# A change to a kernel

A Trainium2 kernel in Tile for eight cores. Each change is traced through the code before it is run; then its result is given, and at the end why.

## The inputs

From the reference program:

~~~python
D_MODEL = 1024
BATCH = 1
SEQ = 1024
DEPTH = 1
N_HEADS_A = 4
HEAD_QK = 64
HEAD_V = 2 * HEAD_QK
ATTN_WIDTH = N_HEADS_A * HEAD_V
Q_BLOCK = 128
CONV_WIDTH = 512
CONV_KERNEL = 31
Q_COLS = N_HEADS_A * 2 * HEAD_QK
K_COLS = N_HEADS_A * 2 * HEAD_QK
V_COLS = ATTN_WIDTH
GLU_COLS = 2 * CONV_WIDTH
GATE_COLS = 2 * D_MODEL
IN_COLS = Q_COLS + K_COLS + V_COLS + GLU_COLS + GATE_COLS
D_FF = ((8 * D_MODEL + 3 * 256 - 1) // (3 * 256)) * 256
N_BUCKETS = 32
MAX_EXACT = 16
MAX_DISTANCE = 128
EPS = 1e-6
NEG_INF = -1e30
kernel_name = 'hybrid_diffattn_conformer_adaln_block'
_first_inputs = setup_float32
_narrow_inputs = setup_float32
~~~

The reference program's inputs, by name, type and shape, before any split over the cores:

~~~text
x: bfloat16 [1, 1024, 1024]
c: bfloat16 [1, 1024]
w_ada: bfloat16 [1, 1024, 6144]
b_ada: bfloat16 [1, 6144]
norm1_g: bfloat16 [1, 1024]
norm2_g: bfloat16 [1, 1024]
final_g: bfloat16 [1024]
w_in: bfloat16 [1, 1024, 4608]
lambda_q1: bfloat16 [1, 64]
lambda_k1: bfloat16 [1, 64]
lambda_q2: bfloat16 [1, 64]
lambda_k2: bfloat16 [1, 64]
rel_bias: bfloat16 [32, 4]
attn_sub_g: bfloat16 [1, 128]
w_o_attn: bfloat16 [1, 512, 1024]
conv_w: bfloat16 [1, 31, 512]
conv_b: bfloat16 [1, 512]
conv_ln_g: bfloat16 [1, 512]
conv_ln_b: bfloat16 [1, 512]
w_o_conv: bfloat16 [1, 512, 1024]
b_o_conv: bfloat16 [1, 1024]
w_out: bfloat16 [1, 1024, 1024]
w_ffn_in: bfloat16 [1, 1024, 5632]
w_ffn_out: bfloat16 [1, 2816, 1024]
~~~

## The kernel

This version passes the check below.

~~~python
import math
import ml_dtypes
import numpy as np
import concourse.bass as bass
from concourse import mybir
BF = mybir.dt.bfloat16
F32 = mybir.dt.float32
HF = mybir.dt.float16
ACT = mybir.ActivationFunctionType
OP = mybir.AluOpType
EPS = 1e-6
GROUPS = [list(range(8))]
WIN = 1152
def input_shard_spec():
    return {}
def _onehot():
    i = np.arange(2048)
    d = 1023 - i
    n = np.maximum(d, 0)
    nf = np.maximum(n, 1).astype(np.float32)
    large = 16 + (np.log(nf / np.float32(16)) / np.float32(math.log(8.0)) * np.float32(16)).astype(np.int32)
    large = np.minimum(large, 31)
    b = np.where(n < 16, n, large)
    b = np.where(d < 0, 32, b)
    oh = np.zeros((33, 2048), np.float32)
    oh[b, i] = 1.0
    return oh.astype(ml_dtypes.bfloat16)
def kernel(tc, ins, outs):
    nc = tc.nc
    out = outs[0]
    V, S, T, G, SP = nc.vector, nc.scalar, nc.tensor, nc.gpsimd, nc.sync
    eye = np.eye(128, dtype=np.float32)
    ident_d = nc.inline_tensor(eye.astype(ml_dtypes.bfloat16), name="identc")
    oh_d = nc.inline_tensor(_onehot(), name="onehotc")
    hm_d = nc.inline_tensor(np.array([[0.0]] + [[1.0]] * 7, np.float32), name="hmaskc")
    tv_d = nc.dram_tensor("tvec", [4, WIN], BF)
    x2d = ins["x"][0]
    wada = ins["w_ada"][0].rearrange("(k p) n -> p k n", p=128)
    win = ins["w_in"][0].rearrange("(k p) n -> p k n", p=128)
    wfi_d = ins["w_ffn_in"][0].rearrange("(k p) n -> p k n", p=128)
    wfo_d = ins["w_ffn_out"][0].rearrange("(k p) n -> p k n", p=128)
    pid = SP.partition_id()
    with (
        tc.sbuf_pool(name="const", bufs=1) as cp,
        tc.sbuf_pool(name="wts", bufs=16) as wp,
        tc.sbuf_pool(name="work", bufs=1) as sp,
        tc.sbuf_pool(name="att", bufs=2) as ap_,
        tc.psum_pool(name="ps", bufs=4) as pp,
        tc.psum_pool(name="pss", bufs=2) as ps2,
        tc.manual_schedule(),
    ):
        def after(a, b):
            tc.add_manual_dep(a.ins, b.ins.name, mybir.DependencyInfo(mybir.DependencyClass.Sync, mybir.DependencyReason.DATA), reason="order of the loads")
        bulk = []
        def throttle(d, depth=2):
            bulk.append(d)
            if len(bulk) > depth:
                after(d, bulk[-1 - depth])
            return d
        def mm():
            return pp.tile([128, 512], F32, name="mm")
        def big():
            return ps2.tile([128, 1024], F32, name="big")
        def slot(shape, dt_):
            return wp.tile(shape, dt_, name="w", tag="w")
        def wload(src):
            t = slot([128, 8, 512], BF)
            throttle(SP.dma_start(t[:], src))
            return t
        cT = cp.tile([128, 8], BF, name="cT")
        S.dma_start(cT[:], ins["c"][0].rearrange("(k p) -> p k", p=128), allow_slow_non_contiguous=True)
        ident = cp.tile([128, 128], BF, name="ident")
        S.dma_start(ident[:], ident_d[:])
        prm = cp.tile([33, 128], BF, name="prm")
        cw = cp.tile([31, 512], BF, name="cw")
        G.dma_start(cw[:], ins["conv_w"][0])
        relb = cp.tile([33, 4], BF, name="relb")
        V.memset(relb[:], -1e30)
        G.dma_start(relb[0:32, :], ins["rel_bias"][:, :])
        for r0, nme, n in ((0, "norm1_g", 8), (8, "norm2_g", 8), (16, "conv_ln_g", 4), (20, "conv_ln_b", 4), (24, "attn_sub_g", 1), (25, "b_o_conv", 8)):
            G.dma_start(prm[r0:r0 + n, :], ins[nme][0].rearrange("(k p) -> k p", p=128))
        wa1 = slot([128, 8, 256], BF)
        SP.dma_start(wa1[:], wada[:, :, bass.ds(pid * 256, 256)])
        b6 = cp.tile([6, 128], BF, name="b6")
        SP.dma_start(b6[0:2, :], ins["b_ada"][0:1, bass.ds(pid * 256, 256)].rearrange("o (k p) -> (o k) p", p=128))
        SP.dma_start(b6[2:6, :], ins["b_ada"][0:1, bass.ds(pid * 512 + 2048, 512)].rearrange("o (k p) -> (o k) p", p=128))
        xs = sp.tile([128, 1024], BF, name="xs")
        SP.dma_start(xs[:], x2d[bass.ds(pid * 128, 128), :])
        xh = sp.tile([32, 1024], BF, name="xh", tag="yT")
        SP.dma_start(xh[:], x2d[bass.ds(((pid + 7) % 8) * 128 + 96, 32), :])
        oh = sp.tile([33, WIN], BF, name="oh", tag="G12")
        SP.dma_start(oh[:], oh_d[:, bass.ds((7 - pid) * 128, WIN)])
        hmask = cp.tile([128, 1], F32, name="hmask")
        SP.dma_start(hmask[:], hm_d[bass.ds(pid, 1), :].partition_broadcast(128))
        wk = slot([128, 8, 512], BF)
        SP.dma_start(wk[:, :, 0:256], win[:, :, 512:768])
        mhalf = cp.tile([128, 4], F32, name="mhalf")
        V.memset(mhalf[:], -0.5)
        ones_f = cp.tile([1, 128], F32, name="ones_f")
        V.memset(ones_f[:], 1.0)
        ones_row = cp.tile([1, 128], BF, name="ones_row")
        V.memset(ones_row[:], 1.0)
        ss = sp.tile([128, 2], F32, name="ss")
        V.memset(ss[:], 1.0)
        hz = cp.tile([128, 512], BF, name="hz")
        V.memset(hz[:], 0.0)
        def heat(n):
            p = mm()
            for _ in range(n):
                T.matmul(p[:], hz[:, 0:128], hz[:], start=True, stop=True)
        heat(9)
        warm = cp.tile([128, 1], F32, name="warm")
        S.activation(warm[:], mhalf[:, 0:1], ACT.Tanh)
        def rsq(t, n):
            return G.tensor_tensor(t, t, mhalf[0:t.shape[0], 0:n], OP.pow)
        th = cp.tile([128, 8], F32, name="th")
        S.activation(th[:], cT[:], ACT.Tanh, scale=0.5)
        cact = cp.tile([128, 8], HF, name="cact")
        V.scalar_tensor_tensor(cact[:], th[:], 1.0, cT[:], OP.add, OP.mult)
        fliph = cp.tile([128, 128], HF, name="fliph")
        V.tensor_copy(fliph[:, ::-1], ident[:])
        identh = cp.tile([128, 128], HF, name="identh")
        V.tensor_copy(identh[:], ident[:])
        cwT = cp.tile([128, 4, 31], F32, name="cwT")
        pcw = pp.tile([128, 4, 32], BF, name="mm", tag="mm")
        for c in range(4):
            T.transpose(pcw[:, c, 0:31], cw[:, c * 128:(c + 1) * 128], ident[0:31, 0:31])
        V.tensor_scalar(cwT[:], pcw[:, :, 0:31], 0.5, None, OP.mult)
        diag = [slot([128, 31, 128], BF) for c in range(4)]
        todo = [(c, j) for c in range(4) for j in range(31)]
        def fill(nv, na):
            for i in range(max(nv, na)):
                if i < nv and todo:
                    c, j = todo.pop(0)
                    V.tensor_scalar(diag[c][:, j, :], ident[:], cwT[:, c, j:j + 1], None, OP.mult)
                if i < na and todo:
                    c, j = todo.pop(0)
                    S.activation(diag[c][:, j, :], ident[:], ACT.Copy, scale=cwT[:, c, j:j + 1])
        fill(6, 0)
        ac1 = cp.tile([128, 8, 2], F32, name="ac1")
        ac2 = cp.tile([128, 8, 4], F32, name="ac2")
        pb6 = pp.tile([128, 6], BF, name="mm", tag="mm")
        T.transpose(pb6[:], b6[:], ident[0:6, 0:6])
        bcol = cp.tile([128, 6], F32, name="bcol")
        V.tensor_copy(bcol[:], pb6[:])
        def ada_mm(w, n, off):
            ps = mm()
            for b in range(n):
                for k in range(8):
                    T.matmul(ps[:, b:b + 1], w[:, k, b * 128:(b + 1) * 128], cact[:, k:k + 1], start=(k == 0), stop=(k == 7))
            cols = sp.tile([128, n], F32, name="cols%d" % n)
            done = V.scalar_tensor_tensor(cols[:], ps[:, 0:n], 0.5, bcol[:, off:off + n], OP.mult, OP.add)
            return cols, done
        def bcast(dst, src, n=1):
            with tc.collective(replica_groups=GROUPS, shared_outs=[dst[:]], sems=1) as cc:
                inc = cc.remote_dma_broadcast_einops(dst[:], src[:], remote_sem=cc.sems[0], repeat="R p f -> S p R f")
                cc.wait_inc(cc.sems[0], inc, acquire=[dst[:]])
        sqj = sp.tile([128, 1024], BF, name="sqj")
        cols1, ada_done = ada_mm(wa1, 2, 0)
        fill(5, 0)
        S.activation(sqj[:], xs[:], ACT.Square, scale=1.0 / 32, accum_out=ss[:, 0:1])
        S.activation(sqj[0:32, :], xh[:], ACT.Square, scale=1.0 / 32, accum_out=ss[0:32, 1:2])
        V.tensor_scalar(ss[:, 0:1], ss[:, 0:1], EPS, None, OP.add)
        fill(4, 0)
        V.tensor_scalar(ss[:, 1:2], ss[:, 1:2], EPS, None, OP.add)
        with tc.collective(replica_groups=GROUPS, shared_outs=[ac1[:]], sems=1) as cc:
            inc = cc.remote_dma_broadcast_einops(ac1[:], cols1[:], remote_sem=cc.sems[0], repeat="R p f -> S p R f")
            gate_in = rsq(ss[:, 0:1], 1)
            rsq(ss[:, 1:2], 1)
            cc.wait_inc(cc.sems[0], inc, acquire=[ac1[:]])
        cbr = cp.tile([1, 512], BF, name="cbr")
        after(SP.dma_start(cbr[:], ins["conv_b"][:, :]), gate_in)
        SP.dma_start(wk[:, :, 256:512], win[:, :, 768:1024])
        wv = slot([128, 8, 512], BF)
        SP.dma_start(wv[:], win[:, :, 1024:1536])
        wq = slot([128, 8, 512], BF)
        SP.dma_start(wq[:], win[:, :, 0:512])
        wug = slot([128, 8, 512], BF)
        SP.dma_start(wug[:], win[:, :, 2048:2560])
        lam4 = cp.tile([1, 4, 64], BF, name="lam4")
        for i, nme in enumerate(["lambda_q1", "lambda_k1", "lambda_q2", "lambda_k2"]):
            SP.dma_start(lam4[:, i, :], ins[nme][0:1, :])
        wul = slot([128, 8, 512], BF)
        bulk.append(SP.dma_start(wul[:], win[:, :, 1536:2048]))
        dgx = sp.tile([128, 128], HF, name="dgx", tag="dgx")
        V.tensor_scalar(dgx[:], ident[:], ss[:, 0:1], None, OP.mult)
        dgh = sp.tile([32, 32], HF, name="dgh")
        V.tensor_scalar(dgh[:], ident[0:32, 0:32], ss[0:32, 1:2], None, OP.mult)
        pprm = pp.tile([128, 33], BF, name="mm", tag="mm")
        T.transpose(pprm[:], prm[:], ident[0:33, 0:33])
        pcol = cp.tile([128, 33], F32, name="pcol")
        V.tensor_copy(pcol[:], pprm[:])
        g1c, g2c = pcol[:, 0:8], pcol[:, 8:16]
        lnc = cp.tile([128, 8], F32, name="lnc")
        V.tensor_scalar(lnc[:], pcol[:, 16:24], 0.5, None, OP.mult)
        sg8 = cp.tile([128, 1], F32, name="sg8")
        V.tensor_scalar(sg8[:], pcol[:, 24:25], 0.8, None, OP.mult)
        pst = [big() for _ in range(2)]
        KO = (0, 4, 1, 5, 2, 6, 3, 7)
        xt = [pst[k // 4][:, (k // 2 % 2) * 512 + (k % 2) * 160:(k // 2 % 2) * 512 + (k % 2) * 160 + 160] for k in range(8)]
        for k in KO:
            T.matmul(xt[k][:, 32:160], xs[:, k * 128:(k + 1) * 128], dgx[:], start=True, stop=True)
        for k in KO:
            T.matmul(xt[k][:, 0:32], xh[:, k * 128:(k + 1) * 128], dgh[:], start=True, stop=True)
        tv = sp.tile([4, WIN], BF, name="tv", tag="x1")
        for i in range(3):
            pb = mm()
            T.matmul(pb[0:4, 0:384], relb[:], oh[:, i * 384:(i + 1) * 384], start=True, stop=True)
            S.copy(tv[:, i * 384:(i + 1) * 384], pb[0:4, 0:384])
        SP.dma_start(tv_d[:, :], tv[:])
        bt = slot([128, 4, 1024], BF)
        bulk.append(SP.dma_start(bt[:], bass.AP(tv_d, 0, [[1, 128], [WIN, 4], [1, 1024]])))
        heat(6)
        fill(10, 4)
        r1 = ac1[:].rearrange("p r f -> p (r f)")
        A1 = cp.tile([128, 8], F32, name="A1")
        V.scalar_tensor_tensor(A1[:], r1[:, 8:16], 1.0, g1c, OP.add, OP.mult)
        hT = sp.tile([128, 8, 160], HF, name="hT", tag="hT")
        for k in KO:
            if k < 4:
                V.tensor_scalar(hT[:, k, :], xt[k], A1[:, k:k + 1], r1[:, k:k + 1], OP.mult, OP.add)
            else:
                S.activation(hT[:, k, :], xt[k], ACT.Identity, bias=r1[:, k:k + 1], scale=A1[:, k:k + 1])
        fill(10, 0)
        kT = sp.tile([128, 512], HF, name="kT")
        vt = sp.tile([128, 512], HF, name="vt")
        kaa = slot([128, 8, 512], HF)
        vaa = slot([128, 8, 512], HF)
        psk = mm()
        for h in range(4):
            for k in KO:
                T.matmul(psk[:, h * 128:(h + 1) * 128], wk[:, k, h * 128:(h + 1) * 128], hT[:, k, 32:160], start=(k == 0), stop=(k == 7))
        S.copy(kT[:], psk[:])
        fill(14, 8)
        psv = mm()
        for k in range(8):
            T.matmul(psv[:], hT[:, k, 32:160], wv[:, k, :], start=(k == 0), stop=(k == 7))
        S.copy(vt[:], psv[:])
        with tc.collective(replica_groups=GROUPS, shared_outs=[kaa[:], vaa[:]], sems=2) as cc:
            i0 = cc.remote_dma_broadcast_einops(kaa[:], kT[:], remote_sem=cc.sems[0], repeat="R p f -> S p R f")
            i1 = cc.remote_dma_broadcast_einops(vaa[:], vt[:], remote_sem=cc.sems[1], repeat="R p f -> S p R f")
            cc.wait_inc(cc.sems[0], i0, acquire=[kaa[:]])
            cc.wait_inc(cc.sems[1], i1, acquire=[vaa[:]])
        qT = sp.tile([128, 512], HF, name="qT")
        psq = mm()
        for h in range(4):
            for k in range(8):
                T.matmul(psq[:, h * 128:(h + 1) * 128], wq[:, k, h * 128:(h + 1) * 128], hT[:, k, 32:160], start=(k == 0), stop=(k == 7))
        q_done = S.activation(qT[:].rearrange("p (h t) -> p h t", h=4)[:, :, ::-1], psq[:].rearrange("p (h t) -> p h t", h=4), ACT.Identity, scale=0.125)
        wa2 = wload(wada[:, :, bass.ds(pid * 512 + 2048, 512)])
        fill(30, 4)
        u = sp.tile([128, 4, 160], BF, name="u")
        tg = sp.tile([128, 320], F32, name="tg")
        for c2 in range(2):
            pl = mm()
            pg = mm()
            for ci in range(2):
                c = c2 * 2 + ci
                for k in range(8):
                    T.matmul(pg[:, ci * 160:ci * 160 + 160], wug[:, k, c * 128:(c + 1) * 128], hT[:, k, :], start=(k == 0), stop=(k == 7))
            if c2 == 0:
                heat(4)
            for ci in range(2):
                c = c2 * 2 + ci
                for k in range(8):
                    T.matmul(pl[:, ci * 160:ci * 160 + 160], wul[:, k, c * 128:(c + 1) * 128], hT[:, k, :], start=(k == 0), stop=(k == 7))
            fill(14, 0)
            S.activation(tg[:], pg[:, 0:320], ACT.Tanh, scale=0.5)
            V.scalar_tensor_tensor(u[:, c2 * 2:c2 * 2 + 2, :].rearrange("p a b -> p (a b)"), tg[:], 1.0, pl[:, 0:320], OP.add, OP.mult)
            V.tensor_scalar(u[:, c2 * 2:c2 * 2 + 2, 0:32], u[:, c2 * 2:c2 * 2 + 2, 0:32], hmask[:], None, OP.mult)
        fill(200, 0)
        ucn = sp.tile([128, 512], HF, name="ucn", tag="ucn")
        us = sp.tile([128, 4, 128], BF, name="us")
        def conv_tail():
            pts = [pp.tile([128, 2, 128], HF, name="mm", tag="mm") for _ in range(2)]
            for c in range(4):
                T.transpose(pts[c // 2][:, c % 2, :], ucn[:, c * 128:(c + 1) * 128], identh[:])
            ut = ap_.tile([128, 512], F32, name="ut", tag="t1")
            uz = ap_.tile([128, 512], F32, name="uz", tag="t2")
            for c in (0, 2, 1, 3):
                if c < 2:
                    V.tensor_scalar(uz[:, c * 128:(c + 1) * 128], pts[0][:, c, :], lnc[:, c:c + 1], lnc[:, 4 + c:5 + c], OP.mult, OP.add)
                else:
                    S.activation(uz[:, c * 128:(c + 1) * 128], pts[1][:, c - 2, :], ACT.Identity, scale=lnc[:, c:c + 1], bias=lnc[:, 4 + c:5 + c])
            S.activation(ut[:], uz[:], ACT.Tanh)
            V.scalar_tensor_tensor(us[:].rearrange("p a b -> p (a b)"), ut[:], 1.0, uz[:], OP.add, OP.mult)
        wg = [wload(win[:, :, 2560 + 512 * i:3072 + 512 * i]) for i in range(4)]
        woc = slot([128, 4, 1024], BF)
        throttle(SP.dma_start(woc[:], ins["w_o_conv"][0].rearrange("(k p) n -> p k n", p=128)))
        woa = slot([128, 4, 1024], BF)
        throttle(SP.dma_start(woa[:], ins["w_o_attn"][0].rearrange("(k p) n -> p k n", p=128)))
        wo = [wload(ins["w_out"][0].rearrange("(k p) n -> p k n", p=128)[:, :, 512 * i:512 * (i + 1)]) for i in range(2)]
        wfi = []
        for i in range(11):
            t = slot([128, 8, 512], BF)
            SP.dma_start(t[:, :, 0:256], wfi_d[:, :, 256 * i:256 * (i + 1)])
            throttle(SP.dma_start(t[:, :, 256:512], wfi_d[:, :, 2816 + 256 * i:2816 + 256 * (i + 1)]))
            wfi.append(t)
        wfo = []
        for i in range(6):
            n = 4 if i < 5 else 2
            t = slot([128, 4, 1024], BF)
            throttle(SP.dma_start(t[:, 0:n, :], wfo_d[:, 4 * i:4 * i + n, :]))
            wfo.append(t)
        fgb = cp.tile([128, 1024], BF, name="fgb")
        SP.dma_start(fgb[:], bass.AP(ins["final_g"], 0, [[0, 128], [1, 1024]]))
        es, dg = {}, {}
        pav = mm()
        ssa = sp.tile([128, 4], F32, name="ssa")
        tgt = sp.tile([128, 16, 128], HF, name="tgt")
        pS, sb, mx, sm, pw, wTs = {}, {}, {}, {}, {}, {}
        def s_mm(h, m):
            p = pS[m] = big()
            for q in range(2):
                T.matmul(p[:, q * 512:(q + 1) * 512], qT[m * 64:(m + 1) * 64, h * 128:(h + 1) * 128],
                         kaa[m * 64:(m + 1) * 64, q * 4:(q + 1) * 4, h * 128:(h + 1) * 128], start=True, stop=True)
        def s_max(h, m):
            sb[m] = ap_.tile([128, 1024], F32, name="sb", tag="sb")
            mx[m] = ap_.tile([128, 1], F32, name="mx", tag="mx")
            V.tensor_tensor_reduce(sb[m][:], pS[m][:], bt[:, h, :], 1.0, -3e38, OP.add, OP.max, mx[m][:])
            V.tensor_scalar(mx[m][:], mx[m][:], -1.0, None, OP.mult)
        def s_exp(h, m):
            es[h, m] = ap_.tile([128, 1024], HF, name="e", tag="e%d" % m)
            sm[m] = ap_.tile([128, 1], F32, name="sm", tag="sm")
            S.activation(es[h, m][:], sb[m][:], ACT.Exp, bias=mx[m][:], accum_out=sm[m][:])
        def s_diag(h, m):
            V.reciprocal(sm[m][:], sm[m][:])
            dg[h, m] = ap_.tile([128, 128], HF, name="d", tag="d%d" % m)
            V.tensor_scalar(dg[h, m][:], ident[:], sm[m][:], lsc[:, 1 + m:2 + m], OP.mult, OP.mult)
        def comb(h, half):
            p = pw[half] = mm()
            for b in range(4):
                blk = half * 4 + b
                for m in range(2):
                    T.matmul(p[:, b * 128:(b + 1) * 128], es[h, m][:, blk * 128:(blk + 1) * 128], dg[h, m][:], start=(m == 0), stop=(m == 1))
        def w_copy(half):
            wTs[half] = ap_.tile([128, 512], HF, name="wT", tag="wT")
            if half == 0:
                V.tensor_copy(wTs[half][:], pw[half][:])
            else:
                S.copy(wTs[half][:], pw[half][:])
        def av(h, half):
            for b in range(4):
                blk = half * 4 + b
                T.matmul(pav[:, h * 128:(h + 1) * 128], wTs[half][:, b * 128:(b + 1) * 128], vaa[:, blk, h * 128:(h + 1) * 128], start=(blk == 0), stop=(blk == 7))
        gp = {}
        def gate_mm(i, j0, j1):
            if j0 == 0:
                gp[i] = mm()
            for j in range(j0, j1):
                for k in range(8):
                    T.matmul(gp[i][:, j * 128:(j + 1) * 128], wg[i][:, k, j * 128:(j + 1) * 128], hT[:, k, 32:160], start=(k == 0), stop=(k == 7))
        def gate_act(i):
            S.activation(tgt[:, i * 4:(i + 1) * 4, :].rearrange("p a b -> p (a b)"), gp[i][:], ACT.Tanh, scale=0.5)
        A2 = cp.tile([128, 8], F32, name="A2")
        r2 = ac2[:].rearrange("p r f -> p (r f)")
        r2h = cp.tile([128, 32], HF, name="r2h")
        G12 = sp.tile([128, 2048], BF, name="G12", tag="G12")
        def ada_rows():
            V.scalar_tensor_tensor(A2[:], r2[:, 16:24], 1.0, g2c, OP.add, OP.mult)
            V.tensor_copy(r2h[:], r2)
            for i in range(4):
                pg = mm()
                for j in range(4):
                    b = (0, 4, 24, 28)[i] + j
                    T.matmul(pg[:, j * 128:(j + 1) * 128], r2h[:, b:b + 1].broadcast_to([128, 128]), identh[:], start=True, stop=True)
                if i % 2:
                    S.activation(G12[:, i * 512:(i + 1) * 512], pg[:], ACT.Identity, scale=0.5 if i < 2 else 1.0)
                else:
                    V.tensor_scalar(G12[:, i * 512:(i + 1) * 512], pg[:], 0.5 if i < 2 else 1.0, None, OP.mult)
        pcv = mm()
        def conv_mm(c):
            T.matmul(pcv[:, c * 128:(c + 1) * 128], ones_row[:], cbr[:, c * 128:(c + 1) * 128], start=True, stop=False)
            for j in range(31):
                T.matmul(pcv[:, c * 128:(c + 1) * 128], u[:, c, j + 2:j + 130], diag[c][:, j, :], start=False, stop=(j == 30))
        conv_mm(0)
        conv_mm(1)
        lp = sp.tile([1, 2, 64], F32, name="lp")
        V.tensor_tensor(lp[:, 0, :], lam4[:, 0, :], lam4[:, 1, :], OP.mult)
        V.tensor_tensor(lp[:, 1, :], lam4[:, 2, :], lam4[:, 3, :], OP.mult)
        ls = sp.tile([1, 2], F32, name="ls")
        V.tensor_reduce(ls[:], lp[:], mybir.AxisListType.X, OP.add)
        le = sp.tile([1, 2], F32, name="le")
        S.activation(le[:], ls[:], ACT.Exp)
        nlam = sp.tile([1, 1], F32, name="nlam")
        V.scalar_tensor_tensor(nlam[:], le[:, 1:2], -0.2, le[:, 0:1], OP.add, OP.subtract)
        lsr = sp.tile([1, 6], F32, name="lsr")
        V.tensor_scalar(lsr[:, 0:1], nlam[:], -1.0, 1.0, OP.mult, OP.max)
        V.tensor_tensor(lsr[:, 0:1], lsr[:, 0:1], nlam[:], OP.max)
        V.reciprocal(lsr[:, 1:2], lsr[:, 0:1])
        V.tensor_tensor(lsr[:, 2:3], nlam[:], lsr[:, 1:2], OP.mult)
        V.tensor_scalar(lsr[:, 3:4], lsr[:, 1:2], lsr[:, 1:2], EPS, OP.mult, OP.mult)
        V.tensor_scalar(lsr[:, 4:5], lsr[:, 1:2], 1.6304772e18, None, OP.mult)
        V.tensor_tensor(lsr[:, 5:6], lsr[:, 4:5], lsr[:, 4:5], OP.mult)
        pls = mm()
        T.matmul(pls[:, 0:6], ones_f[:], lsr[:], start=True, stop=True)
        lsc = sp.tile([128, 6], F32, name="lsc")
        V.tensor_copy(lsc[:], pls[:, 0:6])
        for m in range(2):
            s_mm(0, m)
        for m in range(2):
            s_max(0, m)
            s_exp(0, m)
        for m in range(2):
            s_diag(0, m)
        conv_mm(2)
        conv_mm(3)
        bst = sp.tile([128, 6], F32, name="bst")
        V.bn_stats(bst[:], pcv[:])
        mv = sp.tile([128, 2], F32, name="mv")
        V.bn_aggr(mv[:], bst[:])
        rsu = sp.tile([128, 1], F32, name="rsu")
        V.tensor_scalar(rsu[:], mv[:, 1:2], EPS, None, OP.add)
        rsq(rsu[:], 1)
        cols2, _ = ada_mm(wa2, 4, 2)
        bcast(ac2, cols2)
        for h in range(4):
            nx = h + 1 < 4
            if nx:
                s_mm(h + 1, 0)
                s_max(h + 1, 0)
                s_exp(h + 1, 0)
                s_mm(h + 1, 1)
            if h == 3:
                ada_rows()
            comb(h, 0)
            w_copy(0)
            if h == 0:
                V.tensor_scalar(ucn[:], pcv[:], mv[:, 0:1], rsu[:], OP.subtract, OP.mult)
            gate_mm(h, 0, 2)
            comb(h, 1)
            w_copy(1)
            if nx:
                s_max(h + 1, 1)
                s_exp(h + 1, 1)
            av(h, 0)
            gate_mm(h, 2, 4)
            gate_act(h)
            if h >= 2:
                V.tensor_scalar(tgt[:, h * 4:h * 4 + 4, :], tgt[:, h * 4:h * 4 + 4, :], 1.0, None, OP.add)
            av(h, 1)
            S.activation(sqj[:, 0:128], pav[:, h * 128:(h + 1) * 128], ACT.Square, scale=128 ** -0.5, accum_out=ssa[:, h:h + 1])
            if nx:
                for m in range(2):
                    s_diag(h + 1, m)
            if h == 0:
                conv_tail()
        S.activation(warm[:], mhalf[:, 0:1], ACT.Silu)
        rsa = sp.tile([128, 4], F32, name="rsa")
        V.tensor_scalar(rsa[:], ssa[:], lsc[:, 3:4], None, OP.add)
        rsq(rsa[:], 4)
        yT = sp.tile([128, 8, 128], BF, name="yT", tag="yT")
        at = sp.tile([128, 512], HF, name="at", tag="ucn")
        ycs = []
        for half in range(2):
            pc = mm()
            yc = ap_.tile([128, 512], F32, name="yc", tag="t1")
            for j in range(4):
                dt_ = half * 4 + j
                for k in range(4):
                    T.matmul(pc[:, j * 128:(j + 1) * 128], woc[:, k, dt_ * 128:(dt_ + 1) * 128], us[:, k, :], start=(k == 0), stop=(k == 3))
            if half == 1:
                V.scalar_tensor_tensor(rsa[:], ssa[:], lsc[:, 5:6], rsa[:], OP.is_le, OP.mult)
                V.tensor_tensor(at[:].rearrange("p (a b) -> p a b", a=4), pav[:].rearrange("p (a b) -> p a b", a=4), rsa[:, :, None].broadcast_to([128, 4, 128]), OP.mult)
            for j in range(4):
                dt_ = half * 4 + j
                V.scalar_tensor_tensor(yc[:, j * 128:(j + 1) * 128], pc[:, j * 128:(j + 1) * 128], pcol[:, 25 + dt_:26 + dt_], tgt[:, 8 + dt_, :], OP.add, OP.mult)
            ycs.append(yc)
        pat = pp.tile([128, 4, 128], F32, name="mm", tag="mm")
        for h in range(4):
            T.matmul(pat[:, h, :], at[:, h * 128:(h + 1) * 128], fliph[:], start=True, stop=True)
        an = sp.tile([128, 512], BF, name="an")
        V.tensor_scalar(an[:], pat[:].rearrange("p a b -> p (a b)"), sg8[:], None, OP.mult)
        pas = []
        for half in range(2):
            pa = mm()
            for j in range(4):
                for k in range(4):
                    T.matmul(pa[:, j * 128:(j + 1) * 128], woa[:, k, (half * 4 + j) * 128:(half * 4 + j + 1) * 128], an[:, k * 128:(k + 1) * 128], start=(k == 0), stop=(k == 3))
            pas.append(pa)
        pos = [mm(), mm()]
        for half in range(2):
            ya = ap_.tile([128, 512], F32, name="ya", tag="t2")
            V.scalar_tensor_tensor(ya[:], tgt[:, half * 4:4 + half * 4, :].rearrange("p a b -> p (a b)"), 1.0, pas[half][:], OP.add, OP.mult)
            V.tensor_tensor(yT[:, half * 4:half * 4 + 4, :].rearrange("p a b -> p (a b)"), ya[:], ycs[half][:], OP.add)
            for oh_ in range(2):
                for k in range(half * 4, half * 4 + 4):
                    T.matmul(pos[oh_][:], yT[:, k, :], wo[oh_][:, k, :], start=(k == 0), stop=(k == 7))
        x1 = sp.tile([128, 1024], F32, name="x1", tag="x1")
        x1b = sp.tile([128, 1024], BF, name="x1b", tag="x1b")
        s2 = sp.tile([128, 2], F32, name="s2")
        for half in range(2):
            po = pos[half]
            sl = slice(half * 512, half * 512 + 512)
            t1 = ap_.tile([128, 512], F32, name="t1", tag="t1")
            V.tensor_tensor(t1[:], po[:], G12[:, sl], OP.mult)
            V.tensor_tensor(x1[:, sl], t1[:], xs[:, sl], OP.add)
            S.activation(sqj[:, sl], x1[:, sl], ACT.Square, scale=1.0 / 32, accum_out=s2[:, half:half + 1])
            if half == 0:
                S.copy(x1b[:, sl], x1[:, sl])
            else:
                V.tensor_copy(x1b[:, sl], x1[:, sl])
        rs2 = sp.tile([128, 1], F32, name="rs2")
        V.scalar_tensor_tensor(rs2[:], s2[:, 0:1], EPS, s2[:, 1:2], OP.add, OP.add)
        rsq(rs2[:], 1)
        dg2 = sp.tile([128, 128], HF, name="dg2", tag="dgx")
        V.tensor_scalar(dg2[:], ident[:], rs2[:], None, OP.mult)
        heat(10)
        ph2 = [mm(), mm()]
        h2T = sp.tile([128, 8, 128], BF, name="h2T", tag="hT")
        for k in KO:
            T.matmul(ph2[k // 4][:, (k % 4) * 128:(k % 4) * 128 + 128], x1b[:, k * 128:(k + 1) * 128], dg2[:], start=True, stop=True)
        for k in KO:
            d = ph2[k // 4][:, (k % 4) * 128:(k % 4) * 128 + 128]
            if k < 4:
                V.tensor_scalar(h2T[:, k, :], d, A2[:, k:k + 1], r2[:, 8 + k:9 + k], OP.mult, OP.add)
            else:
                S.activation(h2T[:, k, :], d, ACT.Identity, bias=r2[:, 8 + k:9 + k], scale=A2[:, k:k + 1])
        aff = sp.tile([128, 22, 128], BF, name="aff")
        for i in range(11):
            pf = mm()
            for part in range(2):
                for j in range(2):
                    for k in KO:
                        c0 = part * 256 + j * 128
                        T.matmul(pf[:, c0:c0 + 128], wfi[i][:, k, c0:c0 + 128], h2T[:, k, :], start=(k == 0), stop=(k == 7))
            sg = ap_.tile([128, 256], F32, name="sg", tag="t2")
            S.activation(sg[:], pf[:, 0:256], ACT.Silu)
            V.tensor_tensor(aff[:, 2 * i:2 * i + 2, :].rearrange("p a b -> p (a b)"), sg[:], pf[:, 256:512], OP.mult)
        pz = [mm(), mm()]
        def fo(j, half):
            T.matmul(pz[half][:], aff[:, j, :], wfo[j // 4][:, j % 4, half * 512:half * 512 + 512], start=(j == 0), stop=(j == 21))
        for j in range(18):
            fo(j, 0)
            fo(j, 1)
        for half in range(2):
            for j in range(18, 22):
                fo(j, half)
        s3 = sp.tile([128, 2], F32, name="s3")
        xg = ap_.tile([128, 1024], F32, name="xg", tag="sb")
        for half in range(2):
            sl = slice(half * 512, half * 512 + 512)
            t1 = ap_.tile([128, 512], F32, name="t1", tag="t1")
            V.tensor_tensor(t1[:], pz[half][:], G12[:, 1024 + half * 512:1536 + half * 512], OP.mult)
            V.tensor_tensor(x1[:, sl], t1[:], x1[:, sl], OP.add)
            S.activation(sqj[:, sl], x1[:, sl], ACT.Square, scale=1.0 / 32, accum_out=s3[:, half:half + 1])
        for half in range(2):
            sl = slice(half * 512, half * 512 + 512)
            V.tensor_tensor(xg[:, sl], x1[:, sl], fgb[:, sl], OP.mult)
        rs3 = sp.tile([128, 1], F32, name="rs3")
        V.scalar_tensor_tensor(rs3[:], s3[:, 0:1], EPS, s3[:, 1:2], OP.add, OP.add)
        rsq(rs3[:], 1)
        ob = sp.tile([128, 1024], BF, name="ob", tag="x1b")
        V.tensor_scalar(ob[:, 0:512], xg[:, 0:512], rs3[:], None, OP.mult)
        S.activation(ob[:, 512:1024], xg[:, 512:1024], ACT.Identity, scale=rs3[:])
        oa = [slot([128, 8, 512], BF) for _ in range(2)]
        with tc.collective(replica_groups=GROUPS, shared_outs=[oa[0][:], oa[1][:]], sems=1) as cc:
            inc = 0
            for i in range(2):
                inc += cc.remote_dma_broadcast_einops(oa[i][:], ob[:, i * 512:(i + 1) * 512], remote_sem=cc.sems[0], repeat="R p f -> S p R f")
            cc.wait_inc(cc.sems[0], inc, acquire=[oa[0][:], oa[1][:]])
        for i in range(2):
            SP.dma_start(out[0][:, i * 512:(i + 1) * 512].rearrange("(r p) f -> p r f", p=128), oa[i][:])
~~~

## The check

Each version is built for the chip and then run in the instruction-level simulator with its race detector on. The run must end, and the outputs must be finite and agree with the reference within bounds. A version can fail by a data race, a semaphore race, a deadlock, NaN or inf, wrong values, a read of memory that it has not written, or a refusal by the build. The simulator fills memory that was never written with NaN and refuses most reads of bytes that still belong to an earlier tile. Tile gives a tile its slot at its first write; tiles of one tag take their slots in the order in which the code first writes them, while other ready work may be reordered; a deadlock over slots is found when the kernel is built.

## Change 1, to the kernel above

~~~diff
--- before.py
+++ after.py
@@ -3,6 +3,13 @@
 import numpy as np
 import concourse.bass as bass
 from concourse import mybir
+from concourse.kernels.custom_comms.operand import DstId, remote_transfer
+from concourse.libnrt import (
+    TRN2_NUM_CORES_PER_NODE,
+    PhysicalAddress,
+    get_dma_mask_from_physical,
+    logical_to_physical_core_id,
+)
 BF = mybir.dt.bfloat16
 F32 = mybir.dt.float32
 HF = mybir.dt.float16
@@ -25,6 +32,18 @@
     oh = np.zeros((33, 2048), np.float32)
     oh[b, i] = 1.0
     return oh.astype(ml_dtypes.bfloat16)
+NODE = TRN2_NUM_CORES_PER_NODE
+def _physical(node_id_4):
+    return [logical_to_physical_core_id(lg, node_id_4, trn_type="TRN2") for lg in range(NODE)]
+def _route(arm, rank):
+    phys = _physical(arm.node_id_4 & 1)
+    lg = arm.logical % NODE
+    to = phys[lg - lg % 8 + rank]
+    pa = PhysicalAddress.from_phys(to)
+    return DstId(rid=pa.rid, pnc=pa.pnc), get_dma_mask_from_physical(arm.pa.phys, to)
+def _arms(tc):
+    same = _physical(0) == _physical(1)
+    return tc.SwitchCoreId([mybir.EngineType.Pool], n=NODE if same else 4 * NODE)
 def kernel(tc, ins, outs):
     nc = tc.nc
     out = outs[0]
@@ -553,11 +572,16 @@
         ob = sp.tile([128, 1024], BF, name="ob", tag="x1b")
         V.tensor_scalar(ob[:, 0:512], xg[:, 0:512], rs3[:], None, OP.mult)
         S.activation(ob[:, 512:1024], xg[:, 512:1024], ACT.Identity, scale=rs3[:])
-        oa = [slot([128, 8, 512], BF) for _ in range(2)]
+        oa = [slot([128, 4, 1024], BF) for _ in range(2)]
         with tc.collective(replica_groups=GROUPS, shared_outs=[oa[0][:], oa[1][:]], sems=1) as cc:
-            inc = 0
-            for i in range(2):
-                inc += cc.remote_dma_broadcast_einops(oa[i][:], ob[:, i * 512:(i + 1) * 512], remote_sem=cc.sems[0], repeat="R p f -> S p R f")
-            cc.wait_inc(cc.sems[0], inc, acquire=[oa[0][:], oa[1][:]])
+            for arm in _arms(tc):
+                rank = arm.logical % 8
+                dst, engines = _route(arm, 0)
+                cc.remote_dma_fused([remote_transfer(dst_ids=[dst], dma_engine_mask=engines, remote_sem=cc.sems[0].sem, src=ob[:], dst=oa[rank // 4][:, rank % 4, :])])
+                if rank == 0:
+                    home = _physical(arm.node_id_4 & 1)
+                    lg = arm.logical % NODE
+                    inc = sum(bin(get_dma_mask_from_physical(home[lg + r], home[lg])).count("1") for r in range(8))
+                    cc.wait_inc(cc.sems[0], inc, acquire=[oa[0][:], oa[1][:]])
         for i in range(2):
-            SP.dma_start(out[0][:, i * 512:(i + 1) * 512].rearrange("(r p) f -> p r f", p=128), oa[i][:])
+            SP.dma_start(out[0][i * 512:(i + 1) * 512, :].rearrange("(r p) f -> p r f", p=128), oa[i][:])
~~~

### Trace

1. The diff, hunk by hunk.
   - The imports add `remote_transfer`, `DstId` and physical core helpers. No buffer is touched.
   - The helpers add `_physical`, `_route` and `_arms`. `_route(arm, rank)` gives the destination id and a DMA engine mask. `_arms` opens a `SwitchCoreId` on the Pool engine with NODE or 4*NODE arms.
   - The tile `oa` goes from two `[128, 8, 512]` to two `[128, 4, 1024]` BF tiles, pool `wts`, tag "w".
   - The collective body drops two broadcasts and a wait made by every core. It adds one `remote_dma_fused` per arm, and a `wait_inc` only under `if rank == 0`. It touches `cc.sems[0]`, `ob` and `oa`.
   - The last store changes the output slice from columns `i*512` to rows `i*512`.

2. Space and slots. An old `oa` tile takes 8*512*2 = 8192 bytes per partition, and a new one takes 4*1024*2 = 8192. The tag keeps 16 slots of the same size.
   In order of first write, tag "w" holds wa1 (1), wk (2), diag (3 to 6), wv, wq, wug, wul (7 to 10), bt (11), kaa and vaa (12, 13), wa2 (14), wg (15 to 18), woc, woa (19, 20), wo (21, 22), wfi (23 to 33), wfo (34 to 39) and `oa` (40, 41).
   At the end only wfo's six tiles can still be in use, so there is room for two more. The slots `oa` gets held earlier tiles of weights or similar data. No slot cycle is added.

3. Does the layout match the reference rows? Core r holds rows 128r to 128r+127 in `ob` as `[128, 1024]`.
   The destination is `oa[rank // 4][:, rank % 4, :]`, also `[128, 1024]` BF. Rank 0 lands in oa[0] block 0, rank 3 in oa[0] block 3, rank 4 in oa[1] block 0, rank 7 in oa[1] block 3.
   The store reads `out[0][i * 512:(i + 1) * 512, :].rearrange("(r p) f -> p r f", p=128)`, which gives r = 4 blocks. Row 512i + 128r + p comes from oa[i][p, r, :]. For rank 5 this is i=1, r=1, rows 640 to 767, which is 5*128. The layout closes, provided `oa` is filled.

4. Who fills `oa`, and on which core? The line is `dst, engines = _route(arm, 0)`. Inside, `to = phys[lg - lg % 8 + rank]` with rank = 0, so `to` is the first core of the group of eight.
   For lg = 0, `to = phys[0]`. For lg = 3, `phys[0]`. For lg = 7, `phys[0]`. Every one of the eight sends goes to core 0.
   Core 0 receives eight blocks of `[128, 1024]`, filling both tiles. Cores 1 to 7 receive nothing. In the earlier code, `remote_dma_broadcast_einops(... repeat="R p f -> S p R f")` delivered to every core S.

5. The semaphore on core 0. The wait needs `inc = sum(bin(get_dma_mask_from_physical(home[lg + r], home[lg])).count("1") for r in range(8))`.
   The sender uses `get_dma_mask_from_physical(arm.pa.phys, to)`, the same function with sender and destination in the same order, so the masks agree if `arm.pa.phys` is `home[lg + r]`.
   The Trainium skill's DMA page says each engine taking part posts +1 after its own data has landed, and that only the full count means all data is there. One increment per engine in the mask makes the sum the full count of all eight senders. How `remote_dma_fused` sets the increment is not printed, so this is consistent but not proved. The wait asks for the total, so a partial arrival cannot satisfy it under that reading.

6. Can a remote write reach core 0's slot while an earlier weight is still being read there? `shared_outs=[oa[0][:], oa[1][:]]` still declares the two tiles to the collective on every core, and a collective has ready signals for which its peers wait. How those signals meet the fused form is not printed. No fault follows from the visible lines.

7. The source `ob`. Its halves are written by `V.tensor_scalar(ob[:, 0:512], ...)` and `S.activation(ob[:, 512:1024], ...)`. Each fused send reads `src=ob[:]` in full, and Tile orders the tracked read after both writes. `ob` has tag "x1b" and no later tile takes that slot. This closes.

8. Engine legality. The switch runs on Pool. The operands are SBUF on both sides and BF to BF, so neither PSUM nor a cast is involved. The send is a plain copy. This closes as far as the lines show.

9. What do cores 1 to 7 do after the switch? The stores stand outside both the `if` and the arms:
   `for i in range(2):`
   `SP.dma_start(out[0][i * 512:(i + 1) * 512, :].rearrange("(r p) f -> p r f", p=128), oa[i][:])`.
   No condition on the rank guards them, so all eight cores run both. On core 3 the store for i = 0 reads oa[0], 128 partitions of 8192 bytes.
   Which instruction wrote those bytes on core 3? Not its own send, whose destination is core 0. Not another core's send, by step 4. Not a local copy, since none exists.

10. Could the declaration in `shared_outs` stand in for a write? It can give the tile its slot and order the accesses on each core, but it moves no data. The `acquire` of both tiles is in `wait_inc`, which only the rank 0 arm issues. On core 3 nothing marks the bytes as arrived.
    By step 2 the slot last held an earlier "w" tile, such as a weight, so the bytes still belong to that tile. The check states that the simulator refuses such a read. If that refusal were absent, the stored values would be finite weight data in `out` on seven cores, wrong against the reference wherever those outputs are compared.

11. Might only core 0's output matter? The comparison code is not shown. Even if only core 0 is compared, the reads on cores 1 to 7 still run in the simulator and still touch bytes no one wrote for `oa`. Ignoring their outputs does not remove the reads.

12. The semaphore on cores 1 to 7 receives no remote increment and has no wait, so no hang arises there. Core 0 has senders for its whole count, so no hang is visible there either.

13. Weighing. Layout, space, source order and the count on core 0 close, with the fused send's increment unseen. The fault is the unguarded store on cores 1 to 7, which reads `oa` bytes that the gather to core 0 never writes. It holds on every schedule. The expected first failure is a refused read of another tile's data. Wrong values come second, if the read were let through, and a pass remains possible only if the declared shared output counts as written and only core 0 is compared.

Verdict before the run: it reads memory that it has not written, or goes out of bounds (chance of passing: 27 in 100).

### Result

The version read memory that it had not written, or went out of bounds.

~~~text
concourse.bass_interp.WorkerFailure: Worker process crashed during simulation: 2 (exit code 1), 3 (exit code 1), 4 (exit code 1), 5 (exit code 1), 6 (exit code 1), 7 (exit code 1)
Worker 2 raised RuntimeError: Attempt to read data for sbuf tensor w_1898 (id: 188) accessed memory that's potentially conflicting with
- w_619 (line 84, id: 72)
(The other workers' errors are in this exception's `raised`, and on stderr.)
~~~

## Trying a fix

Steps 9 and 10 found this fault. Worker 2's `w_1898` (id 188) is the `oa` tile being read; `w_619` (id 72) is the earlier "w" tile whose bytes it still holds. Workers 2 to 7 crashed alike. The store has to run only on rank 0, the gather's destination.

~~~diff
--- before.py
+++ after.py
@@ -584,4 +584,6 @@
                     inc = sum(bin(get_dma_mask_from_physical(home[lg + r], home[lg])).count("1") for r in range(8))
                     cc.wait_inc(cc.sems[0], inc, acquire=[oa[0][:], oa[1][:]])
-        for i in range(2):
-            SP.dma_start(out[0][i * 512:(i + 1) * 512, :].rearrange("(r p) f -> p r f", p=128), oa[i][:])
+        for arm in _arms(tc):
+            if arm.logical % 8 == 0:
+                for i in range(2):
+                    G.dma_start(out[0][i * 512:(i + 1) * 512, :].rearrange("(r p) f -> p r f", p=128), oa[i][:])
~~~

Only rank 0 now reads `oa`, after the join and, since `wait_inc` has the `acquire` of both tiles, after the full count; the other ranks never touch those bytes. The store moves to Pool because `_arms` switches that engine. Slots and counts stay as they were. The main risk is that outputs of ranks 1 to 7 are compared too, since they now remain unwritten. A second switch holding ordinary DMAs could also be refused. Both weigh noticeably against a pass. Chance of passing: 62 in 100.

The patched version passed the check.

The pass confirms that the unguarded stores were the fault, and that the check does not need the other seven cores' `out`; the patched version was not run on a chip. The patch cures the fault and keeps the gather. It gives up issuing the stores from `SP`, and adds a second switch on Pool. "Workers 2 to 7 crashed alike" says too much: only worker 2's error is printed.

## Why change 1 failed

The rule comes from the check as stated: most reads of bytes that still belong to an earlier tile are refused, and the printed error shows this one refused. That the tile named by worker 2 is one of the two `oa` tiles is borne out by the repair, which changes only the stores that read `oa` and removes the error. Before the change each broadcast delivered to every core, so every core's own stores read filled tiles. Why worker 8 is absent is not shown.

On hardware those cores would store wrong bytes too: nothing writes `oa` there, so the DMA would copy stale weight or other slot bytes into `out` (not run).

The trace in hindsight. Steps 4, 9 and 10 decided it. The slot list in step 2 recounts to 41 tiles, four for `diag`, eleven for `wfi`, six for `wfo`, two for `oa`. But step 2 is wrong to call that list the order of first write: the `fill` calls first write `diag[1]` after `bt`, and `diag[2]` and `diag[3]` after `wa2`; the count and the conclusion stand. Step 12 is wrong that cores 1 to 7 have no wait: in the failing version the stores after the join wait for the largest count that any arm announces, and the join pads the other arms up to it, so its conclusion of no hang stands. Step 5 left the fused send's increment open and step 6 the ready signals; this result settles neither, though the patched version, with the same sends and count, passed the check. Step 11's doubt is settled: the refused reads stop the run whether or not those outputs are compared, and a version in which seven cores store nothing passes. Step 10's doubt is settled too: `shared_outs` does not make the bytes count as written.

To carry over. When a broadcast to all cores becomes a gather to one, check that every later read of the receive buffer is also confined to that core, or that something else fills the buffer on the other cores first; declaring the buffer in `shared_outs` puts no data in it.
